# A change to a kernel

A Trainium2 kernel in raw Bass. Each change is traced through the code before it is run; then its result is given, and at the end why.

## The inputs

From the reference program:

~~~python
D_MODEL = 1024
BATCH = 1
SEQ = 1024
DEPTH = 2
DEC_BATCH = 1
DEC_SEQ = 64
PAST_LEN = 256
CHUNK = 64
HEAD_DIM = 64
ROPE_THETA = 10000.0
LN_EPS = 1e-5
D_FF = 4 * D_MODEL
A_WIDTH = D_MODEL // 2
A_GROUPS = 8
A_GROUP_DIM = A_WIDTH // A_GROUPS
A_CHUNK = 128
B_HEADS = (D_MODEL // 2) // HEAD_DIM
B_KV_HEADS = 2
B_GROUP = B_HEADS // B_KV_HEADS
B_WINDOW = 128
B_WIN_CHUNKS = B_WINDOW // CHUNK
C_HEADS = D_MODEL // HEAD_DIM
C_KV_HEADS = 4
C_GROUP = C_HEADS // C_KV_HEADS
IDX_HEADS = 4
IDX_DIM = 64
TOPK_MAX = 256
ATTN_QBLOCK = 128
N_EVEN = (DEPTH + 1) // 2
N_ODD = DEPTH // 2
ALPHA = (2.0 * DEPTH) ** 0.25
BETA = (8.0 * DEPTH) ** -0.25
B_Q = B_HEADS * HEAD_DIM
B_KV = B_KV_HEADS * HEAD_DIM
AB_IN = 2 * A_WIDTH + B_Q + 2 * B_KV
AB_OUT = A_WIDTH + B_Q
AB_SPLITS = (A_WIDTH, 2 * A_WIDTH, 2 * A_WIDTH + B_Q, 2 * A_WIDTH + B_Q + B_KV)
C_Q = C_HEADS * HEAD_DIM
C_KV = C_KV_HEADS * HEAD_DIM
C_QI = IDX_HEADS * IDX_DIM
C_OUT = C_Q
_drawn_inputs = setup_inputs
def setup_inputs(seed: int = 0) -> dict:
    key = jax.random.key(seed)
    ks = jax.random.split(key, 24)
    nrm = lambda k, shape, scale: jax.random.normal(k, shape, jnp.float32) * scale
    b_cache = min(B_WINDOW, PAST_LEN)
    return {
        "x_prompt": nrm(ks[0], (BATCH, SEQ, D_MODEL), 1.0),
        "x_sample": nrm(ks[1], (DEC_BATCH, DEC_SEQ, D_MODEL), 1.0),
        "cache_b_k": nrm(ks[2], (N_EVEN, DEC_BATCH, b_cache, B_KV_HEADS, HEAD_DIM), 1.0),
        "cache_b_v": nrm(ks[3], (N_EVEN, DEC_BATCH, b_cache, B_KV_HEADS, HEAD_DIM), 1.0),
        "cache_c_k": nrm(ks[4], (N_ODD, DEC_BATCH, PAST_LEN, C_KV_HEADS, HEAD_DIM), 1.0),
        "cache_c_v": nrm(ks[5], (N_ODD, DEC_BATCH, PAST_LEN, C_KV_HEADS, HEAD_DIM), 1.0),
        "cache_c_idx": nrm(ks[6], (N_ODD, DEC_BATCH, PAST_LEN, IDX_DIM), 1.0),
        "ab_w_in": nrm(ks[7], (N_EVEN, D_MODEL, AB_IN), D_MODEL ** -0.5),
        "a_ln_g": 1.0 + nrm(ks[8], (N_EVEN, A_WIDTH), 0.01),
        "a_ln_b": nrm(ks[9], (N_EVEN, A_WIDTH), 0.01),
        "a_ws": nrm(ks[10], (N_EVEN, A_GROUPS, A_CHUNK, A_CHUNK), A_CHUNK ** -0.5),
        "a_bs": 1.0 + nrm(ks[11], (N_EVEN, A_GROUPS, A_CHUNK), 0.01),
        "b_sinks": nrm(ks[12], (N_EVEN, B_HEADS), 0.5),
        "ab_w_out": nrm(ks[13], (N_EVEN, AB_OUT, D_MODEL), BETA * AB_OUT ** -0.5),
        "c_w_in": nrm(ks[14], (N_ODD, D_MODEL, C_IN), D_MODEL ** -0.5),
        "c_w_out": nrm(ks[15], (N_ODD, C_OUT, D_MODEL), BETA * C_OUT ** -0.5),
        "ln1_g": 1.0 + nrm(ks[16], (DEPTH, D_MODEL), 0.01),
        "ln1_b": nrm(ks[17], (DEPTH, D_MODEL), 0.01),
        "ln2_g": 1.0 + nrm(ks[18], (DEPTH, D_MODEL), 0.01),
        "ln2_b": nrm(ks[19], (DEPTH, D_MODEL), 0.01),
        "ff_w1": nrm(ks[20], (DEPTH, D_MODEL, D_FF), D_MODEL ** -0.5),
        "ff_w2": nrm(ks[21], (DEPTH, D_FF, D_MODEL), BETA * D_FF ** -0.5),
    }
def setup_inputs(seed=0):
    import zlib
    import numpy as np
    out = dict(_drawn_inputs(seed))
    spreads = {}
    factors = {'a_ln_g': 5.936,
     'a_ln_b': 5.743,
     'a_bs': 8.0,
     'b_sinks': 8.0,
     'ln1_g': 3.422,
     'ln1_b': 3.203,
     'ln2_g': 3.463,
     'ln2_b': 3.395,
     'cache_c_v': 2.927}
    for name, (base, spread) in spreads.items():
        noise = np.random.default_rng([zlib.crc32(name.encode()), seed]).standard_normal(out[name].shape)
        drawn = base * np.exp(spread * noise) if base else spread * noise
        out[name] = __import__('jax').numpy.asarray(drawn.astype(out[name].dtype))
    for name, factor in factors.items():
        out[name] = (out[name] * factor).astype(out[name].dtype)
    return out
~~~

## The kernel

This version passes the check below. Parts that the changes do not touch are left out, as marked.

~~~python
from contextlib import ExitStack
import numpy as np
import concourse.bass as bass
from concourse import mybir
ALU = mybir.AluOpType
ACT = mybir.ActivationFunctionType
F32 = mybir.dt.float32
F32R = mybir.dt.float32r
I32 = mybir.dt.int32
P = 128
D = 1024
KT = D // P
SEQ = 1024
DEC = 64
TOK = SEQ + DEC
NP_TILES = SEQ // P
NT = NP_TILES + 1
# ... lines 18 to 27 left out
A_WIDTH = D // 2
A_GROUPS = 8
A_GD = A_WIDTH // A_GROUPS
# ... lines 31 to 44 left out
QUARTER = KT // 4
# ... lines 46 to 60 left out
OWN = NT + 1
# ... lines 62 to 67 left out
def rounds(m):
    return (TOPK if C_RANKED[m] < SAMPLE else TOPK_SAMPLE) // 8
RING = 4
SCORED_EARLY = 3
BISECTED = [1, 2]
# ... lines 73 to 78 stand in the diff
RANGES = [(0, 384), (384, 768), (768, TOK)]
class Room:
    def __init__(self, nc, tag, at, end=None):
        self.nc, self.tag, self.at, self.end = nc, tag, at, end or nc.sbuf_usable_end
    def take(self, name, shape, dtype=F32):
# ... lines 84 to 92 left out
def encoder(nc, aps):
    with ExitStack() as ctx:
        base = Room(nc, "", -(-nc.sbuf_base // 64) * 64)
        act_at = base.at
        A = base.take("act", [P, NT, D])
# ... lines 98 to 116 left out
        xt_hi = split.take("xt_hi", [P, KT, TOK], F32R)
        xt_lo = split.take("xt_lo", [P, KT, TOK], F32R)
# ... lines 119 to 124 left out
        w1_at = (split.end - 2 * 4 * KT * FC) // 128 * 128
        piece = 4 * QUARTER * COLS
        early_c = EarlyPieces(nc, ctx, "c_in_", [base.at + n * 4 * QUARTER * IDX_W for n in range(3)],
# ... lines 128 to 130 left out
        block_ab_in(nc, aps, split.from_here("ab_in_"), keep_b.from_here("ab_in_"), A, xt_hi, xt_lo, va, kb, vb, ident, ident_r, mhalf, ps)
        block_ab_mixer(nc, aps, split.from_here("ab_mix_"), A, va, kb, vb, ident, early_0, ps)
        block_layer(nc, aps, base.from_here("layer0_"), split.from_here("layer0w_"), 0, aps["x"], aps["ab_w_out"], A,
                    xt_hi, xt_lo, ident, mhalf, x2_stored, early_0, ps, early_c)
        block_c_in(nc, aps, Room(nc, "c_in_", split.at, rank0_at), Room(nc, "c_in_scratch_", act_at, act_at + 4 * NT * D),
                   A, xt_hi, xt_lo, kc, vc, ki, qi, wi, idx, top8, bits, ident_r, x2_stored, early_c, ps)
        block_c_mixer(nc, Room(nc, "c_mix_", halves_at, top_at - piece), A, kc, vc, ki, qi, wi, idx, top8, bits,
                      ident, ident_r, early_1, ps)
        block_layer(nc, aps, base.from_here("layer1_"), split.from_here("layer1w_"), 1, aps["x2"], aps["c_w_out"], A,
                    xt_hi, xt_lo, ident, mhalf, y_stored, early_1, ps)
class EarlyPieces:
    def __init__(self, nc, ctx, tag, places, w, c0, width):
        self.arrived = ctx.enter_context(nc.semaphore(tag + "early_arrived"))
        self.pieces = [nc.alloc_sbuf_tensor_at(tag + f"w_early{n}", [P, QUARTER, width], F32, offset=at)
                       for n, at in enumerate(places)]
        self.w, self.columns = w.rearrange("(k p) n -> p k n", p=P), slice(c0, c0 + width)
    def load(self, eng, n):
        eng.dma_start(self.pieces[n][:], self.w[:, QUARTER * n:QUARTER * (n + 1), self.columns]).then_inc(self.arrived, 16)
class Stream:
    def __init__(self, nc, c, tag, room, w, chunks, done, early=(), early_arrived=None):
# ... lines 151 to 155 left out
        self.raw = room.take("w_raw", [P, 2, QUARTER, COLS], F32)
        self.hi = room.take("w_hi", [P, W_SLOTS, QUARTER, COLS], F32R)
        self.lo = room.take("w_lo", [P, W_SLOTS, QUARTER, COLS], F32R)
        self.arrived = [c(nc.semaphore(tag + f"w_arrived{i}")) for i in range(2)]
        self.hi_made = c(nc.semaphore(tag + "w_hi_made"))
        self.lo_made = c(nc.semaphore(tag + "w_lo_made"))
        self.used = c(nc.semaphore(tag + "w_used"))
        self.done = done
# ... lines 164 to 166 left out
    def load(self, eng, n):
# ... lines 168 to 171 left out
        if n >= self.n_early + 2:
            eng.wait_ge(self.lo_made, n - 1)
        eng.dma_start(self.raw_piece(n), self.w[:, QUARTER * q:QUARTER * q + QUARTER, c0:c0 + w]).then_inc(
            self.arrived[(n - self.n_early) % 2], 16)
    def split_hi(self, act, n):
# ... lines 177 to 181 left out
        if n >= W_SLOTS:
            j, q = divmod(n - W_SLOTS, 4)
            if q < 3:
                act.wait_ge(self.used, 3 * j + q + 1)
            else:
                act.wait_ge(self.done, NT * (j + 1))
        act.copy(self.hi[:, n % W_SLOTS, :, 0:w], self.raw_piece(n)).then_inc(self.hi_made, 1)
    def split_lo(self, dve, n):
        w = self.chunks[n // 4][1]
        dve.wait_ge(self.hi_made, n + 1)
        dve.tensor_tensor(self.lo[:, n % W_SLOTS, :, 0:w], self.raw_piece(n),
# ... lines 193 to 215 stand in the diff
        self.pool_tiles = NT - tail
        self.g = room.take(f"{name}_g", [P, width], F32)
        self.b = room.take(f"{name}_b", [P, width], F32)
        self.stats = room.take(f"{name}_stats", [P, 2, 6 * (width // COLS)], F32)
        self.mv = room.take(f"{name}_mv", [P, NT, 2], F32)
# ... lines 221 to 225 left out
        self.shift_ready, self.normalised, self.scaled, self.done = s("shift_ready"), s("normalised"), s("scaled"), s("done")
# ... lines 227 to 236 left out
        r, st = rows(t), self.stats[:, t % 2]
# ... lines 238 to 260 left out
    def offset(self, pool, x, t):
# ... lines 262 to 265 left out
        pool.tensor_tensor(x[0:r], x[0:r], self.b[0:r], ALU.add).then_inc(self.done if t < self.pool_tiles else self.tail_done, 1)
    def wait_done(self, eng, t):
        if t < self.pool_tiles:
            eng.wait_ge(self.done, t + 1)
# ... lines 270 to 277 left out
def block_ab_in(nc, aps, room, x_room, A, xt_hi, xt_lo, va, kb, vb, ident, ident_r, mhalf, ps):
    tag = "ab_in_"
    banks = [ps[:, i] for i in range(8)]
    with ExitStack() as s:
        c = s.enter_context
        chunks = [(0, COLS), (COLS, COLS), (2 * COLS, COLS), (3 * COLS, 2 * P)]
        done = c(nc.semaphore(tag + "products_done"))
        st = Stream(nc, c, tag, room, aps["ab_w_in"], chunks, done)
        ln = Norm(nc, c, tag, room, "a_ln", A_WIDTH, aps["a_ln_g"], aps["a_ln_b"])
        xr = x_room.take("xt_raw", [P, 2, KT, P], F32)
# ... lines 288 to 298 left out
        ready = c(nc.semaphore(tag + "outputs_ready"))
# ... lines 300 to 302 left out
        def _(sp):
            def load_x(t):
                a, b = tok(t)
# ... lines 306 to 331 left out
        def _(act):
            act.wait_ge(consts, 3)
            act.copy(ident_r[:], ident[:]).then_inc(ident_copied, 1)
            def x_high(t):
                a, b = tok(t)
                act.wait_ge(x_arrived[t % 2], 16 * (t // 2 + 1))
                act.copy(xt_hi[:, :, a:b], xr[:, t % 2, :, 0:b - a]).then_inc(x_hi, 1)
            x_high(0)
            for n in range(4):
                st.split_hi(act, n)
            x_high(1)
            for j in range(len(chunks)):
                for t in range(NT):
                    if j == 0 and t + 2 < NT:
# ... lines 346 to 352 stand in the diff
                        g, r = j * NT + t, rows(t)
                        act.wait_ge(done, g + 1)
                        out = A[0:r, t, 0:A_WIDTH] if j == 0 else va[0:r, t]
                        act.activation(out, banks[g % 8][0:r], ACT.Gelu_apprx_tanh).then_inc(evac_act, 1)
                    if j == 1 and t >= 1:
# ... lines 358 to 361 left out
        def _(dve):
# ... lines 363 to 367 left out
            def x_low(t):
                a, b = tok(t)
                dve.wait_ge(x_hi, t + 1)
                dve.tensor_tensor(xt_lo[:, :, a:b], xr[:, t % 2, :, 0:b - a], xt_hi[:, :, a:b],
# ... lines 372 to 375 left out
            for t in range(1, NT):
                x_low(t)
            st.split_lo(dve, 4)
            dve.wait_ge(table_arrived, 32)
            for j in range(len(chunks)):
# ... lines 381 to 387 stand in the diff
                        dve.wait_ge(evac_act, g + 1)
                        ln.statistics(dve, va[:, t], t)
                        if t >= 1:
                            ln.scale(dve, va[:, t - 1], t - 1)
                    if j == 2:
                        dve.wait_ge(done, g + 1)
# ... lines 394 to 400 left out
                    if j == 3:
                        slot = t if t < SAMPLE else NT
                        dve.wait_ge(done, g + 1)
# ... lines 404 to 406 left out
                        dve.tensor_tensor(kb[0:r, slot].rearrange("p (h d) -> p h d", d=HD),
                                          turn[:, 0, 0:2], turn[:, 1, 0:2], ALU.add).then_inc(ready, 1)
                        dve.tensor_copy(vb[0:r, slot], banks[g % 8][0:r, P:2 * P]).then_inc(evac_dve, 1)
                if j == 1:
                    ln.scale(dve, va[:, NT - 1], NT - 1)
# ... lines 412 to 428 stand in the diff
    tag = "ab_mix_"
    banks = [ps[:, i] for i in range(8)]
    with ExitStack() as s:
        c = s.enter_context
        sb = lambda name, shape: room.take(name, shape)
        sem = lambda name: c(nc.semaphore(tag + name))
# ... lines 435 to 442 left out
        E = sb("probs", [P, B_HEADS, 2 * P])
# ... lines 444 to 592 left out
        def _(pe):
# ... lines 594 to 602 left out
            for n in range(A_GROUPS + 1):
# ... lines 604 to 606 left out
                if n < A_GROUPS:
                    mm = pe.matmul(out[:], wsT[:, n], va[:, 0:NP_TILES, n * A_GD:(n + 1) * A_GD], start=True, stop=True)
                else:
                    for g in range(A_GROUPS):
                        mm = pe.matmul(out[0:DEC, g * A_GD:(g + 1) * A_GD], wsT[0:DEC, g, 0:DEC],
                                       va[0:DEC, SAMPLE, g * A_GD:(g + 1) * A_GD], start=True, stop=True)
                mm.then_inc(gate_done, 1)
            def q_transpose(t):
# ... lines 615 to 617 left out
                for b in range(4):
                    mm = pe.transpose(banks[7][:, b * P:b * P + r], A[0:r, t, A_WIDTH + b * P:A_WIDTH + (b + 1) * P],
                                      ident[0:r, 0:r])
                mm.then_inc(qt_done, 1)
            def scores(t):
# ... lines 623 to 627 left out
                for half in range(2):
                    for b in range(4):
                        if t >= 1 and b % 2 == 0:
                            pe.wait_ge(s_read, B_HEADS * (t - 1) + 4 * half + b + 2)
                        mm = pe.matmul(banks[2 * half + b // 2][0:r, (b % 2) * 2 * P:(b % 2) * 2 * P + nk],
                                       qT[half * HD:half * HD + HD, t % 2, b, 0:r], kT_keys(t, half), start=True, stop=True)
                        if b % 2:
                            mm.then_inc(s_done, 1)
            def p_transpose(t):
                r = rows(t)
                for n in range(4):
# ... lines 639 to 641 left out
                    for hh in range(2):
                        for b in range(nblocks(t)):
                            w = kwidth(t, b)
                            at = (2 * hh + b) * P
                            mm = pe.transpose(banks[4 + n % 2][0:w, at:at + r], E[0:r, 2 * n + hh, b * P:b * P + w],
                                              ident[0:r, 0:r])
                    mm.then_inc(pt_done, 1)
            def values(t):
# ... lines 650 to 652 left out
                for h in range(B_HEADS):
# ... lines 654 to 656 left out
                    for b in range(nb):
                        w = kwidth(t, b)
                        mm = pe.matmul(banks[6][0:r, h * HD:(h + 1) * HD], pT[0:w, h, b, 0:r],
                                       vb[0:w, first_slot(t) + b, kv * HD:(kv + 1) * HD], start=(b == 0), stop=(b == nb - 1))
                mm.then_inc(o_done, 1)
# ... lines 662 to 671 left out
class Turn:
    def __init__(self, nc, c, tag, name, A, xt_hi, xt_lo, ident, bank_of):
        self.A, self.hi, self.lo, self.ident, self.bank_of = A, xt_hi, xt_lo, ident, bank_of
        self.turned = c(nc.semaphore(tag + f"{name}_turned"))
        self.hi_made = c(nc.semaphore(tag + f"{name}_hi_made"))
    def transpose(self, pe, n):
        t, h = divmod(n, 2)
        r = rows(t)
        for b in range(4):
            c0 = (4 * h + b) * P
            mm = pe.transpose(self.bank_of(n)[:, b * P:b * P + r], self.A[0:r, t, c0:c0 + P], self.ident[0:r, 0:r])
        mm.then_inc(self.turned, 1)
    def view(self, x, n):
        t, h = divmod(n, 2)
        a, b = tok(t)
# ... lines 687 to 689 left out
    def high(self, act, n):
        act.wait_ge(self.turned, n + 1)
        act.copy(self.view(self.hi, n), self.bank(n)).then_inc(self.hi_made, 1)
    def low(self, dve, n, freed):
        dve.wait_ge(self.hi_made, n + 1)
        dve.tensor_tensor(self.view(self.lo, n), self.bank(n), self.view(self.hi, n), ALU.subtract).then_inc(freed, 1)
def block_layer(nc, aps, room, w_room, layer, resid, w_out, A, xt_hi, xt_lo, ident, mhalf, stored, early, ps, next_early=None):
# ... lines 697 to 700 left out
    G2 = 2 * NT
# ... lines 702 to 704 left out
    RESID = 4
    tag = f"layer{layer}_"
    banks = [ps[:, i] for i in range(8)]
    both = lambda kind, t: [(kind, 2 * t), (kind, 2 * t + 1)]
    EARLY_PIECES = [range(0, 2), range(2, W_SLOTS)]
    GROUPS = both("mix", 0) + both("mix", 1)
    for t in range(NT):
        GROUPS += [("out", 0, t)] + (both("mix", t + 2) if t + 2 < NT else [])
# ... lines 713 to 717 left out
    number = {group: k for k, group in enumerate(GROUPS)}
    SHIFT = (4 - number[TAIL[0][0]]) % 8
    bank_number = lambda group: (number[group] + SHIFT) % 8
    emptied = lambda bank: max(k for k, group in enumerate(GROUPS) if bank_number(group) == bank) + 1
    with ExitStack() as s:
        c = s.enter_context
        sb = lambda name, shape, dt=F32: room.take(name, shape, dt)
        sem = lambda name: c(nc.semaphore(tag + name))
        chunks = [(0, COLS), (COLS, COLS)]
        done = sem("products_done")
        h_room = w_room.from_here(tag)
        st = Stream(nc, c, tag, w_room, w_out, chunks, done, early.pieces, early.arrived)
        w1_at = (w_room.end - 2 * 4 * KT * FC) // 128 * 128
        top = Room(nc, tag, w1_at)
        assert w_room.at <= top.at
        w1_hi, w1_lo = [top.take(n, [P, KT, FC], F32R) for n in ("w1_hi", "w1_lo")]
# ... lines 734 to 739 left out
        w1_raw, w2_raw = sb("w1_raw", [P, KT, FC]), sb("w2_raw", [P, FT, D])
        h_raw = sb("h_raw", [P, 2, 384])
        xr = room.from_here(tag).take("resid", [P, RESID, COLS], F32)
        ln2 = Norm(nc, c, tag, room, "ln2", D, aps["ln2_g"][layer:layer + 1], aps["ln2_b"][layer:layer + 1], tail=2)
        r_arrived = [sem(f"resid_arrived{i}") for i in range(RESID)]
        freed, scaled = sem("banks_freed"), sem("alpha_scaled")
        turns = {"mix": Turn(nc, c, tag, "mix", A, xt_hi, xt_lo, ident, lambda n: banks[bank_number(("mix", n))]),
                 "x1": Turn(nc, c, tag, "x1", A, xt_hi, xt_lo, ident, lambda n: banks[bank_number(("x1", n))])}
# ... lines 748 to 754 left out
        turn2 = Turn(nc, c, tag, "x2", A, xt_hi, xt_lo, ident, lambda n: banks[n % 4])
        reads_before = lambda g: g - 3 if g >= 4 else max(x for x in range(G2) if x % 4 == g % 4) + 1 - G2
# ... lines 757 to 766 left out
        def _(sp):
            def load_resid(g):
                j, t = divmod(g, NT)
                a, b = tok(t)
                if g >= RESID:
                    before = divmod(g - RESID, NT)
                    sp.wait_ge(freed, number[("out",) + before] + 1)
                sp.dma_start(xr[0:b - a, g % RESID], resid[a:b, j * COLS:(j + 1) * COLS]).then_inc(r_arrived[g % RESID], 16)
            for n in range(W_SLOTS + 2):
                st.load(sp, n)
                if n == 1:
                    ln1.load(sp)
                    load_resid(0)
# ... lines 780 to 790 stand in the diff
            with sp.Fori(1, N_FC) as i:
                load_w1(sp, i, True)
                load_w2(sp, i, True)
            if next_early is not None:
                for n in range(len(next_early.pieces)):
                    next_early.load(sp, n)
            for t in range(NT):
                a, b = tok(t)
# ... lines 799 to 824 left out
        def w2_high(act, i, wait):
            act.wait_ge(w2_in, 16 * i + 16)
            if wait:
                act.wait_ge(y_done, G2 * i)
# ... lines 829 to 855 left out
        def _(act):
            for t in range(2):
                for n in (2 * t, 2 * t + 1):
                    turns["mix"].high(act, n)
                for n in EARLY_PIECES[t]:
                    st.split_hi(act, n)
            for t in range(2, NT):
                for n in (2 * t, 2 * t + 1):
                    turns["mix"].high(act, n)
# ... lines 865 to 873 left out
            act.wait_ge(done, G2)
# ... lines 875 to 884 left out
            with act.Fori(0, PAIRS) as m:
                for u in range(2):
                    i = 2 * m + (u + 2)
                    act.wait_ge(y_done, G2 * (i - 1))
# ... lines 889 to 893 left out
            act.wait_ge(y_done, G2 * (N_FC - 3))
# ... lines 895 to 929 left out
        def add_y(dve, i, g):
# ... lines 931 to 934 left out
            dve.wait_ge(y_done, G2 * i + g + 1)
# ... lines 936 to 938 left out
                dve.wait_ge(y_low_read, 2 * i + j + 1)
            dve.tensor_tensor(acc, banks[4 + g % 4][0:r], acc, ALU.add).then_inc(y_read, 1)
        @block.vector
        def _(dve):
            def empty(kind, n):
# ... lines 944 to 950 stand in the diff
                dve.wait_ge(done, g + 1)
                dve.scalar_tensor_tensor(out=A[0:r, t, j * COLS:(j + 1) * COLS], in0=xr[0:r, g % RESID], scalar=ALPHA,
                                         in1=banks[bank_number(("out", j, t))][0:r], op0=ALU.mult, op1=ALU.add).then_inc(freed, 1)
            for k, group in enumerate(GROUPS):
                if group[0] != "out":
                    empty(*group)
                    if group in (("mix", 1), ("mix", 3)):
                        for n in EARLY_PIECES[group[1] // 2]:
                            st.split_lo(dve, n)
                    if group == ("x1", 2 * (NT - 1 - LAG) + 1):
                        ln1.scale(dve, A[:, NT - 1], NT - 1)
                    if group == ("x1", 2 * (NT - 2) + 1):
                        w2_low(dve, 0)
                else:
                    _, j, t = group
# ... lines 966 to 968 left out
                    if j == 1:
                        dve.wait_ge(freed, k + 1)
# ... lines 971 to 977 left out
            for g in range(G2):
                add_y(dve, 0, g)
            w2_low(dve, 1)
            with dve.Fori(0, PAIRS) as m:
                for u in range(2):
# ... lines 983 to 986 left out
                    for g in range(G2):
# ... lines 988 to 992 left out
            for g in range(G2):
# ... lines 994 to 998 left out
            for t in range(NT + LAG):
                if t < NT:
                    add_y(dve, N_FC - 2, 2 * t)
                    add_y(dve, N_FC - 2, 2 * t + 1)
                    dve.wait_ge(y_read, G2 * (N_FC - 2) + 2 * t + 2)
# ... lines 1004 to 1011 left out
        def first_group(pe, i, g):
# ... lines 1013 to 1017 left out
            for k in range(KT):
                w = slice(f * P, (f + 1) * P)
                pe.matmul(out, w1_hi[:, k, w], xt_hi[:, k, a:b], start=(k == 0), stop=False)
                pe.matmul(out, w1_hi[:, k, w], xt_lo[:, k, a:b], start=False, stop=False)
                mm = pe.matmul(out, w1_lo[:, k, w], xt_hi[:, k, a:b], start=False, stop=(k == KT - 1))
            mm.then_inc(h_done, 1)
# ... lines 1024 to 1027 left out
        def second_product(pe, i, buf, prior, last=False):
            pe.wait_ge(w2_lo_made, i + 1)
            pe.wait_ge(h_lo_made, G1 * i + G1)
            for g in range(G2):
                t, j = divmod(g, 2)
                a, b = tok(t)
                if prior or g >= 4:
                    pe.wait_ge(y_read, G2 * i + reads_before(g))
                else:
                    pe.wait_ge(freed, emptied(4 + g % 4))
# ... lines 1038 to 1041 left out
                if last:
                    k = slice(j * COLS // P, (j + 1) * COLS // P)
                    parts += [(1 - buf, f, w2_place(w1_hi, f)[:, k], w2_place(w1_lo, f)[:, k]) for f in range(FT)]
                for n, (hb, f, high, low) in enumerate(parts):
# ... lines 1046 to 1049 left out
                    if t < SAMPLE:
                        pe.matmul(out, h_hi(hb, f, a, b), high, start=(n == 0), stop=False)
                        pe.matmul(out, h_hi(hb, f, a, b), low, start=False, stop=False)
                        mm = pe.matmul(out, h_lo(hb, f, a, b), high, start=False, stop=end)
                    else:
# ... lines 1055 to 1058 left out
                        if end:
                            mm = both_parts()
                mm.then_inc(y_done, 1)
                if last and layer == 0 and j == 1 and t >= LAG:
# ... lines 1063 to 1072 left out
        def _(pe):
            def turn_group(kind, n):
                k = number[(kind, n)]
                if k >= 8:
                    pe.wait_ge(freed, k - 7)
                if kind == "x1":
                    ln1.wait_done(pe, n // 2)
                turns[kind].transpose(pe, n)
# ... lines 1081 to 1088 stand in the diff
                pe.wait_ge(freed, max(emptied(n), number[("x1", 2 * (-(-RANGES[n][1] // P) - 1) + 1)] + 1))
                first_group(pe, 0, n)
                if n < len(TAIL):
                    for group in TAIL[n]:
                        turn_group(*group)
# ... lines 1094 to 1106 left out
            second_product(pe, N_FC - 2, 0, True, last=True)
# ... lines 1108 to 1118 left out
class Ranking:
    def __init__(self, nc, c, tag, first, idx, top8, wi, rel, where):
        self.first, self.idx, self.top8, self.wi, self.rel, self.where = first, idx, top8, wi, rel, where
# ... lines 1122 to 1125 left out
        self.last = {}
    def count(self, m, i):
        return IDX_HEADS * (m - self.first) + i
# ... lines 1129 to 1139 left out
    def step(self, m, ins):
        self.steps += 1
        self.last[m] = self.steps
        ins.then_inc(self.chain, 1)
    def mix(self, dve, m, i):
# ... lines 1145 to 1157 left out
    def prompts(self, m):
        return sum(t < SAMPLE for t in C_RANKED[self.first:m + 1])
    def eight(self, m):
        return self.top8[0:rows(C_RANKED[m]), m % RING]
    def find(self, dve, ranks):
        for m in ranks:
            if m in self.last:
                dve.wait_ge(self.chain, self.last[m])
# ... lines 1166 to 1168 left out
    def mark(self, dve, ranks):
        for m in ranks:
            dve.wait_ge(self.chain, self.last[m])
# ... lines 1172 to 1175 left out
    def close(self, dve, m):
        dve.wait_ge(self.chain, self.last[m])
        self.step(m, dve.tensor_scalar(self.scored(m), self.scored(m), TAKEN, MASKED, ALU.not_equal, ALU.mult))
    def product(self, pe, out, q, m, ki_hh, ki_ll):
        t = C_RANKED[m]
        k0, nk = key0(t), nkeys(t)
        for c0 in range(0, nk, COLS):
            w = min(COLS, nk - c0)
            at = out[c0 // COLS][0:rows(t), 0:w]
            pe.matmul(at, q, ki_hh[:, k0 + c0:k0 + c0 + w], start=True, stop=False)
            mm = pe.matmul(at, q, ki_ll[:, k0 + c0:k0 + c0 + w], start=False, stop=True)
        mm.then_inc(self.i_done, 1)
class Bisect:
    def __init__(self, nc, c, tag, room, scored, bits):
# ... lines 1190 to 1193 left out
        sem = lambda what: [c(nc.semaphore(tag + f"{what}{m}")) for m in BISECTED]
# ... lines 1195 to 1223 left out
        self.normal, self.cut = sb("threshold_normal", [P, n]), sb("threshold", [P, n])
# ... lines 1225 to 1246 left out
        nk, scored, cut = nkeys(C_RANKED[m]), self.scored(m), self.cut[:, i:i + 1]
# ... lines 1248 to 1265 left out
def copy_key_quad(copy, out, bank, quad):
    full = [sl for sl in quad if sl != OWN]
    last = copy(out[:, full[0] * P:(full[-1] + 1) * P], bank[:, 0:len(full) * P])
    if OWN in quad:
        last = copy(out[:, OWN * P:OWN * P + DEC], bank[:, len(full) * P:len(full) * P + DEC])
    return last
KEY_PARTS = [(slice(0, OWN), P), (slice(OWN, KEY_SLOTS), DEC)]
def block_c_in(nc, aps, room, scratch, A, xt_hi, xt_lo, kc, vc, ki, qi, wi, idx, top8, bits, ident_r, x2_stored, early, ps):
    tag = "c_in_"
    banks = [ps[:, i] for i in range(8)]
# ... lines 1276 to 1278 left out
    with ExitStack() as s:
        c = s.enter_context
        chunks = [(IDX_COL, IDX_W), (C_Q, 2 * C_KVW), (0, COLS), (COLS, COLS)]
        done = c(nc.semaphore(tag + "products_done"))
        st = Stream(nc, c, tag, room, aps["c_w_in"], chunks, done, early.pieces, early.arrived)
# ... lines 1284 to 1297 left out
        for i, first in enumerate([2 * NT - 1, 2 * NT]):
            slots = [g for g in range(first, 4 * NT) if g != 3 * NT - 1]
# ... lines 1300 to 1312 left out
        tiles = lambda x: x.rearrange("(t p) c -> p t c", p=P)
        CACHE = slice(NP_TILES, NP_TILES + 2)
        heads_of = lambda x, r: x[0:r].rearrange("p (h d) -> p h d", d=HD)
        HI_BANKS, LO_BANKS, Q_BANKS = [4, 5, 6], [7, 4, 5], [6, 4, 5]
        @block.sync
        def _(sp):
            for n in range(W_SLOTS + 2):
                st.load(sp, n)
                if n == 2:
                    sp.dma_start(table[:, 0:NP_TILES], tiles(aps["rope"][0:SEQ])).then_inc(loaded, 16)
                    sp.dma_start(table[0:DEC, SAMPLE], aps["rope"][SEQ:TOK]).then_inc(loaded, 16)
            sp.dma_start(kc[:, CACHE], tiles(aps["cache_c_k"])).then_inc(loaded, 16)
            sp.dma_start(vc[:, CACHE], tiles(aps["cache_c_v"])).then_inc(loaded, 16)
            for h in range(2):
                sp.dma_start(ki[:, CACHE, h * HD:(h + 1) * HD], tiles(aps["cache_c_idx"])).then_inc(loaded, 16)
# ... lines 1328 to 1330 left out
            sp.dma_start(tiles(aps["p_c_k"]), kc[:, 0:NP_TILES]).then_inc(stored, 16)
            sp.dma_start(tiles(aps["p_c_v"]), vc[:, 0:NP_TILES]).then_inc(stored, 16)
            sp.dma_start(tiles(aps["p_c_idx"]), ki[:, 0:NP_TILES, 0:HD]).then_inc(stored, 16)
# ... lines 1334 to 1349 left out
        def _(act):
# ... lines 1351 to 1376 left out
                for _, i, k in sorted(steps_at.get(g, [])):
                    if k == 0:
                        act.wait_ge(ranking.barred, ranking.prompts(BISECTED[i]))
                    bisect.signs(act, i, k, junk(i))
            act.wait_ge(ranking.relu_done, SCORED_EARLY * IDX_HEADS)
# ... lines 1382 to 1388 stand in the diff
        @block.vector
        def _(dve):
            links = [0]
            def link(ins):
                links[0] += 1
# ... lines 1394 to 1396 left out
                st.split_lo(dve, n)
            dve.wait_ge(loaded, 96)
            for j in range(len(chunks)):
                for t in range(NT):
                    g, r = j * NT + t, rows(t)
# ... lines 1402 to 1408 stand in the diff
                    for half, i, k in moves:
                        if half == 0 and j >= 2:
                            bisect.move(dve, i, k)
                    dve.wait_ge(done, g + 1)
                    if g >= 1:
# ... lines 1414 to 1433 left out
                    if j == 1:
# ... lines 1435 to 1442 left out
                        for m, i in ITEMS_AT.get(t, []):
                            ranking.mix(dve, m, i)
# ... lines 1445 to 1454 left out
        def _(pe):
            turn = lambda bank, at, src: pe.transpose(bank[:, at:at + src.shape[0]].bitcast(F32R), src,
                                                      ident_r[0:src.shape[0], 0:src.shape[0]])
            def turn_queries(m):
                r = rows(C_RANKED[m])
                pe.wait_ge(qi_lo_made, m + 1)
                for h in range(IDX_HEADS):
                    mm = turn(banks[Q_BANKS[m]], h * P, qi_tok[0:r, m, h].rearrange("p two d -> p (two d)"))
                mm.then_inc(q_turned, 1)
            def beside(t):
                if t == 1:
                    pe.wait_ge(ih_made, len(KEY_PARTS))
                    for n, quad in enumerate(KEY_QUADS):
                        for b, sl in enumerate(quad):
                            mm = turn(banks[HI_BANKS[n]], b * P, ih[0:rows_of_slot(sl), sl])
                        mm.then_inc(hi_turned, 1)
                if t == 2:
                    pe.wait_ge(il_made, len(KEY_PARTS))
                    pe.wait_ge(hi_copied, len(KEY_QUADS))
                    for n, quad in enumerate(KEY_QUADS):
                        for b, sl in enumerate(quad):
                            mm = turn(banks[LO_BANKS[n]], b * P, il[0:rows_of_slot(sl), sl])
                        mm.then_inc(lo_turned, 1)
                    turn_queries(0)
                if t == 3:
                    pe.wait_ge(lo_copied, len(KEY_QUADS))
                    turn_queries(1)
                    turn_queries(2)
                if t == 4:
                    pe.wait_ge(q_copied, SCORED_EARLY)
                for m, i in ITEMS_AT.get(t, []):
                    y = ranking.count(m, i)
                    if m >= 1:
                        pe.wait_ge(ranking.relu_done, max(y - 1, IDX_HEADS))
# ... lines 1489 to 1501 stand in the diff
    ORDER, RANKED, FIRST = C_ORDER, C_RANKED, UNRANKED
    NR = len(RANKED)
    slot0 = lambda t: 0 if t < SAMPLE else NP_TILES
    blocks = lambda t: -(-nkeys(t) // P)
# ... lines 1506 to 1515 left out
    def spread(m, count, lo, hi):
        for j in range(count):
            rounds_at[lo + j * (hi - lo) // count].append(m)
    for m, parts in {3: [(13, 18, 48), (11, 48, 64), (8, 64, 80)], 4: [(5, 53, 64), (12, 64, 80), (15, 80, 96)],
                     5: [(4, 69, 80), (11, 80, 96), (17, 96, 112)], 6: [(2, 85, 96), (10, 96, 112), (20, 112, 128)]}.items():
        assert sum(count for count, _, _ in parts) == rounds(m)
        for count, lo, hi in parts:
            spread(m, count, lo, hi)
# ... lines 1524 to 1527 left out
    place, before, owner, at = {}, {}, {}, 0
    for use in uses:
# ... lines 1530 to 1532 left out
        before[use] = sorted({owner[b] for b in place[use] if b in owner})
# ... lines 1534 to 1544 left out
    with ExitStack() as s:
        c = s.enter_context
        sb = lambda name, shape, dt=F32: room.take(name, shape, dt)
        sem = lambda name: c(nc.semaphore(tag + name))
# ... lines 1549 to 1564 left out
        E = sb("probs", [P, 2, SEQ])
# ... lines 1566 to 1578 left out
        banks = [ps[:, i] for i in range(8)]
# ... lines 1580 to 1634 left out
        def _(act):
# ... lines 1636 to 1680 left out
            def copy_probs(x):
# ... lines 1682 to 1685 left out
                for g in range(groups(t)):
                    nb = min(4, blocks(t) - 4 * g)
                    bank = quads(banks[4 + n[0] % 2], r)
                    last = width(t, 4 * g + nb - 1)
                    if last == P:
                        copy(pT[:, x % 2, 4 * g:4 * g + nb, 0:r], bank[:, 0:nb])
                    else:
                        act.wait_ge(turned, n[0] + 1)
                        act.copy(pT[:, x % 2, 4 * g:4 * g + nb - 1, 0:r], bank[:, 0:nb - 1])
                        copy(pT[0:last, x % 2, 4 * g + nb - 1, 0:r], bank[0:last, nb - 1])
# ... lines 1696 to 1732 left out
        def _(dve):
            def scores(x):
# ... lines 1735 to 1740 left out
                elif h == 0 and p > FIRST:
                    dve.wait_ge(ranking.chain, ranking.last[p - FIRST])
# ... lines 1743 to 1760 left out
            for x in range(HP * NT):
                p, h = divmod(x, HP)
                left = list(rounds_at[x])
                together = sorted(set(left))
                if len(together) == 1:
                    ranking.find(dve, together)
                    scores(x)
                    ranking.mark(dve, together)
                    left.remove(together[0])
# ... lines 1770 to 1774 left out
                for m, i in mixes_at[x]:
                    if i == 0 and m > SCORED_EARLY:
                        dve.wait_ge(s_read, begin[m])
                    ranking.mix(dve, m, i)
                while left:
                    together = sorted(set(left))
                    ranking.take(dve, together)
                    for m in together:
# ... lines 1783 to 1791 left out
        def _(pe):
            n = [0]
            def group(pairs, unit):
# ... lines 1795 to 1797 left out
                for at, src, r in pairs:
                    out = bank[0:src.shape[1], at:at + r]
                    mm = pe.transpose(out if unit is ident else out.bitcast(F32R), src, unit[0:r, 0:r])
                mm.then_inc(turned, 1)
                n[0] += 1
            flat = lambda x: x.rearrange("p two d -> p (two d)")
            def unit(u):
                kind, slots = UNITS[u]
                r = srows(slots[0])
                for split, made in ((kh, kh_made), (kl, kl_made)):
                    pe.wait_ge(made, u + 1)
                    group([(b * P, split[u % KRING][0:r, b * P:(b + 1) * P], r)
                           for b in range(C_KV if kind == "k" else len(slots))], ident_r)
            def queries(p, g):
# ... lines 1812 to 1814 left out
                group([(i * P, flat(q_tok[0:r, 4 * g + i]), r) for i in range(4)], ident_r)
            def banks_of(use):
                for kind, *which in before[use]:
# ... lines 1818 to 1823 left out
            def idx_queries(m):
                r = rows(RANKED[m])
                pe.wait_ge(qi_lo_made, m - SCORED_EARLY + 1)
                group([(h * P, flat(qi_tok[0:r, m % 2, h]), r) for h in range(IDX_HEADS)], ident_r)
                idx_group[m] = n[0]
            def item(m, i):
                if i == 0:
                    pe.wait_ge(copied, max(idx_group[m], unit_groups[2], unit_groups[3]))
                ranking.product(pe, banks_of(("item", m, i)), qiS[:, i, 0:rows(RANKED[m])], m, ki_hh, ki_ll)
            query_groups, unit_groups = {}, {}
            def scores(x):
# ... lines 1835 to 1843 left out
                for c0 in range(0, nk, COLS):
# ... lines 1845 to 1847 left out
                    mm = pe.matmul(at, q, k_ll[:, kv, k0 + c0:k0 + c0 + w], start=False, stop=True)
                mm.then_inc(s_done, 1)
            def transposes(x):
# ... lines 1851 to 1853 left out
                for g in range(groups(t)):
                    group([(b % 4 * P, E[0:r, x % 2, b * P:b * P + width(t, b)], r)
                           for b in range(4 * g, min(4 * g + 4, blocks(t)))], ident)
            def values(x, at):
# ... lines 1858 to 1865 left out
                for kb in range(blocks(t)):
                    w = width(t, kb)
                    mm = pe.matmul(banks[6 + b][0:r, o:o + HD], pT[0:w, x % 2, kb, 0:r],
                                   vc[0:w, slot0(t) + kb, kv * HD:(kv + 1) * HD], start=(kb == 0), stop=(kb == blocks(t) - 1))
                mm.then_inc(o_done, 1)
# ... lines 1871 to 1875 left out
            ready = {}
            issued = 0
            for x in range(-1, HP * NT):
# ... lines 1879 to 1884 left out
                if x >= 0:
                    transposes(x)
                    ready[x] = n[0]
# ... lines 1888 to 1897 left out
                    if x >= 1:
                        values(x - 1, ready[x - 1])
            values(HP * NT - 1, ready[HP * NT - 1])
# ... lines 1901 to 1960 left out
~~~

## The check

Each version is built for the chip and then run in the instruction-level simulator with its race detector on. The run must end, and the outputs must be finite and agree with the reference within bounds. A version can fail by a data race, a semaphore race, a deadlock, NaN or inf, wrong values, a read of memory that it has not written, or a refusal by the build. The simulator fills memory that was never written with NaN and refuses most reads of bytes that still belong to an earlier tile. The race detector takes semaphore waits and drains, with what follows from them, as order. Queue order serves between TensorE's matmuls and transposes, except in the row-tile case below; on another engine it does not order a compute instruction's write after an earlier compute instruction's read, whatever the distance. It also counts as data races, when nothing orders them, two engines on one PSUM bank and 32-partition quadrant, reads included; two matmuls from different row tiles of one tiling mode into one bank and quadrant; and two Pool instructions in which different Q7 cores both read or both write the same 16 partitions, the cores being counted from each operand's start partition. A wait on an engine's compute instruction covers its earlier compute instructions. Most reads of SBUF or PSUM bytes last written under another tensor's name are refused, padding included.

## Change 1, to the kernel above

~~~diff
--- before.py
+++ after.py
@@ -73,6 +73,7 @@
 STEPS = 32
 IDX_WIDTH = [max(nkeys(t) for t in C_RANKED[n::RING]) for n in range(RING)]
 rows_of_slot = lambda sl: DEC if sl == OWN else P
+LAST_TWO = [[t] for t in range(NT - 2)] + [range(NT - 2, NT)]
 KEY_QUADS = [range(s0, min(s0 + 4, KEY_SLOTS)) for s0 in range(0, KEY_SLOTS, 4)]
 def tok(t):
     return t * P, t * P + rows(t)
@@ -193,23 +194,27 @@
                           self.hi[:, n % W_SLOTS, :, 0:w], ALU.subtract).then_inc(self.lo_made, 1)
     def next_pieces(self, j):
         return range(4 * j + W_SLOTS, min(4 * j + 4 + W_SLOTS, self.n))
-    def product(self, pe, out, t, j, xt_hi, xt_lo):
-        a, b = tok(t)
+    def product(self, pe, tiles, j, xt_hi, xt_lo, ready):
         w = self.chunks[j][1]
         for q in range(4):
             n = 4 * j + q
-            if t == 0:
-                pe.wait_ge(self.lo_made, n + 1)
             s = n % W_SLOTS
-            for k in range(QUARTER):
-                kk = QUARTER * q + k
-                first, last = kk == 0, kk == KT - 1
-                pe.matmul(out[0:b - a, 0:w], xt_hi[:, kk, a:b], self.hi[:, s, k, 0:w], start=first, stop=False)
-                pe.matmul(out[0:b - a, 0:w], xt_hi[:, kk, a:b], self.lo[:, s, k, 0:w], start=False, stop=False)
-                mm = pe.matmul(out[0:b - a, 0:w], xt_lo[:, kk, a:b], self.hi[:, s, k, 0:w], start=False, stop=last)
-            if t == NT - 1 and q < 3:
-                mm.then_inc(self.used, 1)
-        mm.then_inc(self.done, 1)
+            for t, out in tiles:
+                a, b = tok(t)
+                if q == 0:
+                    ready(t)
+                if t == 0:
+                    pe.wait_ge(self.lo_made, n + 1)
+                for k in range(QUARTER):
+                    kk = QUARTER * q + k
+                    first, last = kk == 0, kk == KT - 1
+                    pe.matmul(out[0:b - a, 0:w], xt_hi[:, kk, a:b], self.hi[:, s, k, 0:w], start=first, stop=False)
+                    pe.matmul(out[0:b - a, 0:w], xt_hi[:, kk, a:b], self.lo[:, s, k, 0:w], start=False, stop=False)
+                    mm = pe.matmul(out[0:b - a, 0:w], xt_lo[:, kk, a:b], self.hi[:, s, k, 0:w], start=False, stop=last)
+                if t == NT - 1 and q < 3:
+                    mm.then_inc(self.used, 1)
+                if q == 3:
+                    mm.then_inc(self.done, 1)
 class Norm:
     def __init__(self, nc, c, tag, room, name, width, g_row, b_row, tail=0):
         self.width, self.g_row, self.b_row = width, g_row, b_row
@@ -346,7 +351,7 @@
                         x_high(t + 2)
                     if j == 0 and t == NT - 2:
                         st.split_hi(act, 4)
-                    if t == NT - 1:
+                    if t == NT - 2:
                         for n in st.next_pieces(j):
                             st.split_hi(act, n)
                     if j < 2:
@@ -381,7 +386,7 @@
                 for t in range(NT):
                     g, r = j * NT + t, rows(t)
                     turn = tmp[0:r, g % 2]
-                    if t == NT - 1:
+                    if t == NT - 2:
                         for n in st.next_pieces(j):
                             st.split_lo(dve, n)
                     if j == 1:
@@ -412,17 +417,17 @@
         @block.tensor
         def _(pe):
             for j in range(len(chunks)):
-                for t in range(NT):
-                    g = j * NT + t
+                def ready(t):
                     if j == 0:
                         pe.wait_ge(x_lo, t + 1)
-                    before = g - 8
+                    before = j * NT + t - 8
                     if before >= 0:
                         if before < 2 * NT:
                             pe.wait_ge(evac_act, before + 1)
                         else:
                             pe.wait_ge(evac_dve, before + 1 - 2 * NT)
-                    st.product(pe, banks[g % 8], t, j, xt_hi, xt_lo)
+                for tiles in LAST_TWO:
+                    st.product(pe, [(t, banks[(j * NT + t) % 8]) for t in tiles], j, xt_hi, xt_lo, ready)
 def block_ab_mixer(nc, aps, room, A, va, kb, vb, ident, early, ps):
     CACHE, OWN = SAMPLE, NT
     KEY_ORDER = [*range(NP_TILES), OWN, CACHE]
@@ -780,11 +785,11 @@
                     load_resid(1)
             load_w1(sp, 0, False)
             load_w2(sp, 0, False)
-            for g in range(2, NT + RESID - 1):
+            for g in range(2, NT + RESID - 2):
                 load_resid(g)
             for n in range(W_SLOTS + 2, st.n):
                 st.load(sp, n)
-            for g in range(NT + RESID - 1, G2):
+            for g in range(NT + RESID - 2, G2):
                 load_resid(g)
             sp.wait_ge(freed, number[("out", 1, NT - 1)] + 1)
             ln2.load(sp)
@@ -944,7 +949,7 @@
                 turns[kind].low(dve, n, freed)
             def add_resid(j, t):
                 g, r = j * NT + t, rows(t)
-                if t == NT - 1:
+                if t == NT - 2:
                     for n in st.next_pieces(j):
                         st.split_lo(dve, n)
                 dve.wait_ge(r_arrived[g % RESID], 16 * (g // RESID + 1))
@@ -1081,8 +1086,14 @@
             for k, group in enumerate(GROUPS[:number[TAIL[0][0]]]):
                 if group[0] == "out":
                     _, j, t = group
-                    pe.wait_ge(freed, max(k - 7, number[("mix", 2 * t + 1)] + 1 if j == 0 else 0))
-                    st.product(pe, banks[bank_number(group)], t, j, xt_hi, xt_lo)
+                    def ready(t):
+                        k = number[("out", j, t)]
+                        pe.wait_ge(freed, max(k - 7, number[("mix", 2 * t + 1)] + 1 if j == 0 else 0))
+                    together = [t]
+                    if j == 0 and t >= NT - 2:
+                        together = [NT - 2, NT - 1] if t == NT - 2 else []
+                    if together:
+                        st.product(pe, [(t, banks[bank_number(("out", j, t))]) for t in together], j, xt_hi, xt_lo, ready)
                 else:
                     turn_group(*group)
             for n in range(NR):
@@ -1382,7 +1393,7 @@
             signs(2 * NT - 1)
             for j in range(2, len(chunks)):
                 for t in range(NT):
-                    if t == NT - 1:
+                    if t == NT - 2:
                         for n in st.next_pieces(j):
                             st.split_hi(act, n)
                     signs(j * NT + t)
@@ -1402,7 +1413,7 @@
                     turn = tmp[0:r]
                     slot = t if t < SAMPLE else OWN
                     bank = banks[g % 4][0:r]
-                    if t == NT - 1:
+                    if t == NT - 2:
                         for n in st.next_pieces(j):
                             st.split_lo(dve, n)
                     moves = sorted(steps_at.get(g, []))
@@ -1489,13 +1500,14 @@
                     ranking.product(pe, [banks[b] for b in item_banks(m, i)], qiS[:, m, i, 0:rows(C_RANKED[m])], m,
                                     ki_hh, ki_ll)
             for j in range(len(chunks)):
-                for t in range(NT):
+                def ready(t):
                     g = j * NT + t
                     if g >= 4:
                         pe.wait_ge(read, g - 3)
-                    st.product(pe, banks[g % 4], t, j, xt_hi, xt_lo)
+                for tiles in [[t] for t in range(NT)] if j == 1 else LAST_TWO:
+                    st.product(pe, [(t, banks[(j * NT + t) % 4]) for t in tiles], j, xt_hi, xt_lo, ready)
                     if j == 1:
-                        beside(t)
+                        beside(tiles[0])
 def block_c_mixer(nc, room, A, kc, vc, ki, qi, wi, idx, top8, bits, ident, ident_r, next_early, ps):
     tag = "c_mix_"
     NS, HP = KEY_SLOTS, C_HEADS
~~~

### Trace

1. Hunks in order.
 - Constants: adds `LAST_TWO` = [0]…[6], [7,8].
 - `Stream.product`: takes a list of (tile, bank), runs piece q over all its tiles, and calls `ready(t)` at q == 0. `used` and `done` are still incremented.
 - ab_in ACT and DVE: splits of the next pieces move from t = 8 to t = 7.
 - ab_in PE: tiles 7 and 8 are paired.
 - block_layer SP: `load_resid(11)` moves behind the remaining weight loads.
 - block_layer DVE: `split_lo` moves to t = 7. PE: pairs ("out",0,7) and ("out",0,8).
 - c_in ACT (j >= 2) and DVE (every j): splits move to t = 7. PE: pairs the last tiles except at j = 1, where `beside` follows each tile.

2. Names and closures. `ready` is defined inside the loop that fixes `j` and is called before `j` changes. In block_layer its `k` is local, so the outer `k` is untouched, and the comprehension's `t` is local too. `NT` precedes `LAST_TWO`. No tensor or operand is new.

3. Accumulation in `product` for [7,8]. Order: tile 7 q0 (`start` at kk = 0), tile 8 q0 (its own start), 7 q1, 8 q1, up to 8 q3. Can one start flag wipe the other sum? The PSUM page says a first matmul clears bits in its own bank only. In ab_in the banks are (9j+7)%8 and (9j+8)%8; in c_in the same numbers mod 4; in block_layer consecutive numbers mod 8. They always differ, and each tile sees kk 0..7 in order.

4. Counts of `used` and `done`. `if t == NT - 1 and q < 3` gives three `used` per chunk, from tile 8's quarters 0, 1, 2. Tile 7's same quarter is issued before, and matmuls complete in program order, so `used >= 3j+q+1` covers both readers of the slot. At q == 3, tile 7 increments `done` to 9j+8, then tile 8 to 9j+9. A consumer waiting `done >= g + 1` gets its own group finished. Slot q = 3 is refilled after `act.wait_ge(self.done, NT * (j + 1))`, which covers tile 8's last matmul. Single-tile lists reduce to the old sequence. The weights need no wait at 7 and 8, since t = 0 waited `lo_made` for all four pieces of this chunk.

5. W_SLOTS is not printed as a constant. The prologue splits 0..3, then 4, then `next_pieces(j)`, which fits 5, so `next_pieces(0)` = 5..8.

6. ab_in, j = 0. ACT at t = 7 has evacuated groups 0..6. It runs `split_hi(4)`, then 5, 6, 7, 8, needing used 1, 2, 3 and done 9. Can PE reach done 9 without group 7 being evacuated? `ready(7)`: x_lo >= 8, before = -1. `ready(8)`: x_lo >= 9, before = 0, evac_act >= 1. `x_high(8)` is issued by ACT at t = 6, and DVE runs every `x_low` before its `split_lo(4)`. PE finishes both tiles. Raw slots: load(n) waits lo_made n-1; DVE does `split_lo(5)` and onwards at j = 0, t = 7, keeping pace with ACT. No cycle shows. The SP order in this block is left out.

7. ab_in, j = 1. `split_hi` 9..12 needs used 4, 5, 6 and done 18. PE groups 16 and 17 need evac_act 9 and 10, while ACT has given 16. DVE reaches t = 7 after evac_act >= 16, also given. For j = 2, groups 25 and 26 need evac_act 18 and evac_dve 1; DVE has already read group 18. Pieces 13..15 need only `used`. At j = 3 the range is empty.

8. block_layer PE. Numbers: mix 0..3 are 0..3, seven triples fill 4..24, then out(0,7) = 25 and out(0,8) = 26. `ready(7)`: max(18, number of mix 15 (21) + 1) = 22. `ready(8)`: max(19, 25) = 25. DVE frees through 24 before touching group 25, so tile 8's wait needs nothing from tile 7. Tile 8's product starts in group 18's bank, freed by then. At index 26 `together` is empty, so nothing is issued twice. j = 1 stays single, with `next_pieces(1)` empty.

9. block_layer DVE and SP. DVE at (0,7) does `split_lo` 5, 6, 7 before freeing group 25. Piece 7 is loaded by `range(W_SLOTS + 2, st.n)`. Does SP reach that load? Before it come `load_resid(2..10)`, and residual 10 waits freed of out(0,6), number 22 + 1, which is given. The old bound would have put residual 11 first, waiting on group 25: a cycle. The hunk `range(2, NT + RESID - 2)` removes it. load(7) waits lo_made >= 6, which `split_lo(5)` supplies. Residual 7 for DVE's next wait was loaded earlier. ACT's placement of pieces 5..7 is in omitted lines; they need used 1..3, which the pair supplies without DVE.

10. c_in with 4 banks. `ready`: read >= g-3. j = 0: group 7 needs read 4, group 8 needs 5; DVE at t = 7 is well past that even if it lags by a group. j = 2: group 26 needs read 23; DVE has handled the groups up to about 24. ACT splits 13..15 at t = 7 before `signs(25)`, and DVE splits before the half 0 moves of 25. Both sides moved together, so a sign never waits for a move queued behind a split that needs that sign.

11. c_in, j = 1, where PE is unpaired but DVE still splits at t = 7. `split_lo` 9..12 needs ACT's hi of 12, so done 18, so PE tile 8, which comes after `beside(7)`. Tile 8 itself needs read >= 14, given. `beside(7)` waits `relu_done` >= y-1 for its items. Those relus are on ACT, and a relu may need a `rel` buffer freed by a DVE mix that now stands behind `split_lo` at t = 7. Is that a cycle? `ITEMS_AT`, the depth of `rel`, and ACT's order of relus and splits for j < 2 (1351 to 1376) are left out. The PE wait trails by two items. With two `rel` buffers and up to four items at t = 7, the last needed relu would depend on a mix from t <= 6. That bound rests on assumed depths, and ACT's placement of pieces 9..12 remains unseen, so no printed line proves a cycle and none fully excludes it.

12. c_in, j = 0. DVE at t = 7 waits hi of 5..8, hence done 9. The pair gives this with no help from group 7. SP's first loop covers pieces 0 to 6, of which the first three were loaded early, and raw reuse follows `lo_made`.

13. PSUM bank sharing. Tile 8 now opens its bank while tile 7 is unfinished, yet `ready(8)` waits for the last reader of that very bank. No engine reads it before `done` reaches 9j+9.

14. Weighing. Values, flags, counts and bank order all hold. The riskiest new access is tile 8's first matmul in block_layer, issued before group 25 is complete; `pe.wait_ge(freed, max(k - 7, number[("mix", 2 * t + 1)] + 1 ...))` with k = 26 closes it. The remaining danger is a hang in c_in at j = 1, through unseen ACT order. The forecast is a pass, with deadlock as the main alternative.

Verdict before the run: it passes the check (chance of passing: 75 in 100).

### Result

The version passed the check. It also gave the right result on a Trainium2 chip.

## Why change 1 passed

A near version deadlocked:

~~~text
DeadlockException: Deadlock detected!
simulate(): machine quiescent with 43 timeline(s) still parked — deadlock:
  core 0 I-2779: parked on SemWait { wait: SyncWait { sync_type: semaphore, id: 182, ant_name: Some("layer0_banks_freed"), wait_mode: sem_ge_imm, wait_value: Some(26), wait_reg: None }, receive_overhead_ns: 0 }
  core 0 I-2842: parked on SemWait { wait: SyncWait { sync_type: semaphore, id: 162, ant_name: Some("layer0_ln1_var_ready"), wait_mode: sem_ge_imm, wait_value: Some(1), wait_reg: None }, receive_overhead_ns: 35 }
[cut]
~~~

From that version to this one:

~~~diff
--- before.py
+++ after.py
@@ -786,9 +786,9 @@
             load_w1(sp, 0, False)
             load_w2(sp, 0, False)
-            for g in range(2, NT + RESID - 1):
+            for g in range(2, NT + RESID - 2):
                 load_resid(g)
             for n in range(W_SLOTS + 2, st.n):
                 st.load(sp, n)
-            for g in range(NT + RESID - 1, G2):
+            for g in range(NT + RESID - 2, G2):
                 load_resid(g)
             sp.wait_ge(freed, number[("out", 1, NT - 1)] + 1)
~~~

The place most easily broken is the layer block, where DVE now runs `split_lo` at `if t == NT - 2:`, before it frees ("out", 0, 7), group 25. `next_pieces(0)` ends with piece 7 (taking W_SLOTS as 5, which its line does not print). SP loads piece 7 only in `for n in range(W_SLOTS + 2, st.n)`.

In this version `range(2, NT + RESID - 2)` ends at residual 10, which waits for 22 + 1 = 23 frees. DVE has already given these. `load(7)` then needs `lo_made` 6, which the split of piece 5 gives. Residual 11 follows.

The near version's `NT + RESID - 1` put residual 11 first. Its wait is `number[("out", 0, 7)] + 1` = 26, exactly the message's wait on `layer0_banks_freed`. DVE would free group 25 only after splitting piece 7, whose load stands behind that wait: a cycle. I-2779 is likely SP. The wait on `layer0_ln1_var_ready` is likely downstream.

In the original kernel the split stood at `t == NT - 1`, after group 25 was freed, so residual 11 could go first.

The deciding rule comes from the code: an in-order queue must not put a wait ahead of the load which that wait depends on.

The trace in hindsight. The forecast was right. Step 9 decided it: it computed residual 10's wait as 23, placed residual 11 behind group 25, and named the cycle that the old bound would make. The near run confirms it with value 26. Step 5's slot count is inferred, since the line defining W_SLOTS is left out. Step 11 rested on left-out lines and assumed depths of `rel`. The pass, in the simulator and on the chip, settles that doubt: no hang in the second chunk of `block_c_in`. It also settles step 9's doubt over where ACT splits pieces 5 to 7, and step 6's over the left-out SP order.

To carry over. When a split of streamed weights moves ahead of the operation that frees a bank, check every wait on that free which stands, on the loading queue, before the load the split needs.
